# A change to a kernel

A Trainium2 kernel in raw Bass. Each change is traced through the code before it is run; then its result is given, and at the end why.

## The inputs

From the reference program:

~~~python
D_MODEL = 1024
BATCH = 1
SEQ = 1024
DEPTH = 2
NUM_MIXERS = 3
HEAD_DIM = 128
D_INNER = 2 * D_MODEL
MEM_HEADS = 4
MEM_LEN = 256
MIX_HEADS = D_INNER // HEAD_DIM - MEM_HEADS
A_KV_HEADS = MIX_HEADS // 3
A_GROUP = MIX_HEADS // A_KV_HEADS
A_WINDOW = 128
B_GROUPS = ((128, 1), (512, 4), (2048, 16))
NA_ROWS = 8
NA_COLS = 16
GRID_W = 64
ROPE_THETA = 500000.0
ROPE_DIMS = HEAD_DIM // 4
LN_EPS = 1e-5
ALPHA = (2 * DEPTH) ** 0.25
BETA = (8 * DEPTH) ** -0.25
NEG_INF = -1e30
N_A = len(range(0, DEPTH, NUM_MIXERS))
N_B = len(range(1, DEPTH, NUM_MIXERS))
N_C = len(range(2, DEPTH, NUM_MIXERS))
SPLIT_A = (MIX_HEADS * HEAD_DIM, A_KV_HEADS * HEAD_DIM, A_KV_HEADS * HEAD_DIM, MEM_HEADS * HEAD_DIM, D_INNER)
SPLIT_B = (len(B_GROUPS) * MIX_HEADS * HEAD_DIM, MIX_HEADS * HEAD_DIM, MIX_HEADS * HEAD_DIM, MEM_HEADS * HEAD_DIM, D_INNER)
SPLIT_C = (MIX_HEADS * HEAD_DIM, MIX_HEADS * HEAD_DIM, MIX_HEADS * HEAD_DIM, MEM_HEADS * HEAD_DIM, D_INNER)
def setup_inputs(seed: int = 0) -> dict:
    key = jax.random.key(seed)
    ks = jax.random.split(key, 12)
    nrm = jax.random.normal
    f32 = jnp.float32
    x = nrm(ks[0], (BATCH, SEQ, D_MODEL), f32)
    mem = nrm(ks[1], (BATCH, MEM_LEN, D_MODEL), f32)
    w_in_a = nrm(ks[2], (N_A, D_MODEL, sum(SPLIT_A)), f32) * D_MODEL ** -0.5
    sink_a = nrm(ks[3], (N_A, MIX_HEADS), f32)
    w_in_b = nrm(ks[4], (N_B, D_MODEL, sum(SPLIT_B)), f32) * D_MODEL ** -0.5
    w_in_c = nrm(ks[5], (N_C, D_MODEL, sum(SPLIT_C)), f32) * D_MODEL ** -0.5
    rpb_c = nrm(ks[6], (N_C, MIX_HEADS, 2 * NA_ROWS - 1, 2 * NA_COLS - 1), f32) * 0.1
    w_mkv = nrm(ks[7], (DEPTH, D_MODEL, 2 * MEM_HEADS * HEAD_DIM), f32) * D_MODEL ** -0.5
    w_out = nrm(ks[8], (DEPTH, D_INNER, D_MODEL), f32) * (D_INNER ** -0.5 * BETA)
    ln_g = 1.0 + 0.05 * nrm(ks[9], (DEPTH, D_MODEL), f32)
    ln_b = 0.02 * nrm(ks[10], (DEPTH, D_MODEL), f32)
    return {"x": x, "mem": mem, "w_in_a": w_in_a, "sink_a": sink_a, "w_in_b": w_in_b,
            "w_in_c": w_in_c, "rpb_c": rpb_c, "w_mkv": w_mkv, "w_out": w_out,
            "ln_g": ln_g, "ln_b": ln_b}
def setup_inputs(seed=0):
    import zlib
    import numpy as np
    out = dict(_drawn_inputs(seed))
    spreads = {}
    factors = {'mem': 3.847, 'sink_a': 8.0, 'w_mkv': 3.595}
    for name, (base, spread) in spreads.items():
        noise = np.random.default_rng([zlib.crc32(name.encode()), seed]).standard_normal(out[name].shape)
        drawn = base * np.exp(spread * noise) if base else spread * noise
        out[name] = __import__('jax').numpy.asarray(drawn.astype(out[name].dtype))
    for name, factor in factors.items():
        out[name] = (out[name] * factor).astype(out[name].dtype)
    return out
~~~

## The kernel

This version passes the check below. Parts that the changes do not touch are left out, as marked.

~~~python
from contextlib import ExitStack
import numpy as np
import concourse.bass as bass
from concourse import mybir
F32 = mybir.dt.float32
F32R = mybir.dt.float32r
ALU = mybir.AluOpType
ACT = mybir.ActivationFunctionType
P = 128
D = 1024
L = 1024
MEM = 256
DH = 128
HEADS = 12
# ... lines 15 to 18 left out
DEPTH = 2
ALPHA = (2 * DEPTH) ** 0.25
LN_EPS = 1e-5
ROPE = DH // 4
# ... lines 23 to 26 left out
HALF = 512
TILES = L // P
NE = D_INNER // P
# ... lines 30 to 37 left out
B_Q, B_K = 0, 3 * HEADS * DH
B_V = B_K + HEADS * DH
# ... lines 40 to 42 left out
STEPS = 4 * PRODUCTS
PAIRS = (20, 40)
FIRST_PAIR = (0, 20)
# ... lines 46 to 49 left out
OUT_STAGE = (LAYER_STAGE[0] + PRODUCTS * PAIRS[0], LAYER_STAGE[1] + PRODUCTS * PAIRS[1])
STAGES = OUT_STAGE[1] + OUT_STAGES
LAYER_LOAD = (MKV_STAGES, MKV_STAGES + 4 * PAIRS[0] + OUT_STAGES)
OUT_LOAD = (LAYER_LOAD[0] + 4 * PAIRS[0], LAYER_LOAD[1] + 4 * PAIRS[1])
LOADS = OUT_LOAD[1] + OUT_STAGES
RAW, RING, AHEAD = 6, 4, 3
# ... lines 56 to 62 left out
def stage_of(g, j):
    layer = layer_of(g)
    return LAYER_STAGE[layer] + PRODUCTS * (g - FIRST_PAIR[layer]) + j
def load_of(g, m):
    layer = layer_of(g)
    return LAYER_LOAD[layer] + 4 * (g - FIRST_PAIR[layer]) + m
# ... lines 69 to 71 left out
    for layer in range(DEPTH):
# ... lines 73 to 78 left out
def landed_value(load):
    return 16 * (load // RAW + 1)
class Dest:
    def __init__(self, buf, kind, rot=0, order=1):
        self.buf, self.kind, self.rot, self.order = buf, kind, rot, order
        self.rope = kind in ("k", "q")
        self.factor = -SCALE if kind in ("q", "m") else 1.0
    def pieces(self, h):
        first = h * HALF
        if self.order > 1 or first >= self.rot:
            return [(first - self.rot, first, HALF)]
        return [(0, self.rot, HALF - self.rot), (L - self.rot, 0, self.rot)]
    def views(self, h, parts=P):
        buf = self.buf[0:parts, :]
        if self.order > 1:
            d, n = self.order, HALF // self.order
            return [(buf.rearrange("p (r n) -> p r n", r=d)[:, :, h * n:(h + 1) * n],
                     lambda v: v.rearrange("p (n r) -> p r n", r=d))]
        def taker(a, n):
            return lambda v: v[:, a:a + n]
        return [(buf[:, at:at + n], taker(t - h * HALF, n)) for at, t, n in self.pieces(h)]
class Pair:
    def __init__(self, g, first, second, columns):
# ... lines 102 to 110 stand in the diff
        if gates == [1]:
            self.gates = [(1, 1, 21, 22), (1, 0, 29, 30)]
        elif gates == [0, 1]:
# ... lines 114 to 116 left out
class Job:
    def __init__(self, start, tiles, order, values, out, group=0, sink=None, whole=True, stat=0,
                 needs=()):
        self.start, self.tiles, self.order, self.values, self.out = start, tiles, order, values, out
        self.group, self.sink, self.whole, self.stat = group, sink, whole, stat
        self.needs = dict(needs)
        self.number = 0
# ... lines 124 to 129 left out
def dilated(v, d):
    return v.rearrange("p (n r) -> p r n", r=d)
def encoder(nc, x, mem, w_in_a, sink_a, w_in_b, w_mkv, w_out, ln_g, ln_b,
            rope_cos, rope_sin, mask_a, mask_b, mask_w, mask_b2, identity, out):
    ctx = ExitStack()
    with ctx:
        def sb(name, shape, dt=F32):
            return ctx.enter_context(nc.sbuf_tensor(name, shape, dt))
        def sem(name):
            return ctx.enter_context(nc.semaphore(name))
# ... lines 140 to 145 left out
        raw = sb("raw", [P, RAW, HALF])
        sums = sb("sums", [P, 2, HALF])
        ring = sb("ring", [P, RING, 2, HALF], F32R)
        trig = sb("trig", [P, 2, L])
        cosb, sinb = trig[0:ROPE, 0], trig[0:ROPE, 1]
# ... lines 151 to 157 left out
        m_b, m_w, m_b2 = masks[:, 0:2 * P], masks[:, 2 * P:4 * P], masks[:, 4 * P:5 * P]
# ... lines 159 to 161 left out
        low, zsum = soft[:, 0], soft[:, 1]
# ... lines 163 to 165 left out
        work = sb("work", [P, WORDS])
# ... lines 167 to 191 left out
        b_k, b_k16, b_v = at(2048, L), at(3072, L), at(4096, L)
        wT = at(4096, 3 * HALF).rearrange("p (g n) -> p g n", g=3)
        b_v16, b_vbuf = at(5632, L), [at(6656, L), at(7680, L)]
        b_pT = [at(8704 + 256 * b, 256) for b in range(2)]
        b_o0 = [at(9216, L), at(10240, L)]
        b_o = [None, at(11264, L), at(12288, L)]
        b_gate = at(13312, L)
        b_s = [at(16384 + 256 * b, 256) for b in range(3)]
        bank = [ctx.enter_context(nc.psum_tensor(f"bank{i}", [P, HALF], F32)) for i in range(8)]
        PB, SB, TB, OB = bank[0:2], bank[2:4], bank[4:6], bank[6:8]
# ... lines 202 to 214 left out
        consts = sem("consts")
# ... lines 216 to 218 left out
        raw_in = [sem(f"raw_in{s}") for s in range(RAW)]
        s1_done = sem("s1_done")
        s2_done = sem("s2_done")
        s3_done = sem("s3_done")
        s4_done = sem("s4_done")
        w_hi = sem("w_hi")
        w_lo = sem("w_lo")
# ... lines 226 to 245 left out
        rope_turned = sem("rope_turned")
        rope_mul = sem("rope_mul")
        rope_done = sem("rope_done")
        k16_done = sem("k16_done")
# ... lines 250 to 252 left out
        s_ready = sem("s_ready")
        s_free = sem("s_free")
# ... lines 255 to 258 left out
        o_free = sem("o_free")
# ... lines 260 to 262 left out
        stored = {name: sem(f"stored_{name}") for name in ("o0", "o1", "o2", "o3", "vb0", "q0")}
        spilled = sem("spilled")
        mq_in = sem("mq_in")
        soft_rows_done = sem("soft_rows_done")
        soft_out = sem("soft_out")
# ... lines 268 to 274 stand in the diff
        y_full = [sem("y_full0"), sem("y_full1")]
        y_hi = sem("y_hi")
        y_lo = sem("y_lo")
# ... lines 278 to 291 left out
        pairs = []
        def add_pair(w, c0, d0, c1, d1):
            pairs.append(Pair(len(pairs), d0, d1, (w, c0, c1)))
# ... lines 295 to 306 left out
        add_pair(w_in_a[0], A_MQ + DH, Dest(mq_a[1], "m"), A_G + (HEADS - 1) * DH, gate_a)
        add_pair(w_in_a[0], A_MQ + 2 * DH, Dest(mq_a[2], "m"), A_G + HEADS * DH, gate_a)
        add_pair(w_in_a[0], A_MQ + 3 * DH, Dest(mq_a[3], "m"), A_G + (HEADS + 1) * DH, gate_a)
        add_pair(w_in_a[0], A_G + (HEADS + 2) * DH, Dest(a_k[0], "g"), A_G + (HEADS + 3) * DH, gate_a)
        def b_col(g, i):
            return B_Q + (g * HEADS + i) * DH
        gate_b = Dest(b_gate, "g")
# ... lines 314 to 320 stand in the diff
            else:
                add_pair(w_in_b[0], b_col(2, i), q, B_G + (i - 1) * DH, gate_b)
        mq_b = [b_v16, b_q[0], b_q[1], b_k]
        add_pair(w_in_b[0], B_MQ + DH, Dest(mq_b[1], "m"), B_MQ + 2 * DH, Dest(mq_b[2], "m"))
        add_pair(w_in_b[0], B_MQ + 3 * DH, Dest(mq_b[3], "m"), B_G + (HEADS - 1) * DH, gate_b)
        mg_b = [b_q[2], b_k16, b_v16, b_gate]
        add_pair(w_in_b[0], B_G + HEADS * DH, Dest(mg_b[0], "g"),
                 B_G + (HEADS + 1) * DH, Dest(mg_b[1], "g"))
        add_pair(w_in_b[0], B_G + (HEADS + 2) * DH, Dest(mg_b[2], "g"),
                 B_G + (HEADS + 3) * DH, Dest(mg_b[3], "g"))
        def step_at(layer, pair, s):
            return STEPS * pair + s
        def pair_at(layer, T, offset):
            n, s = divmod(T - offset, STEPS)
            if s or not 0 <= n < PAIRS[layer]:
                return None
# ... lines 337 to 349 stand in the diff
                    gate_no[g, e, h] = len(gate_no)
        def landed(g, e, h):
            return ((c11_done, c12_done), (c21_done, c22_done))[e][h], g + 1
        def ready(g, e, h):
            if pairs[g].dests[e].rope:
                return rope_done, rope_no[g, e, h] + 1
            return landed(g, e, h)
        def a_tiles(q, k):
            tiles = []
            for t in range(TILES):
                lo, hi = max(t - 1, 0), min(t + 2, TILES)
                m0 = (lo - t + 1) * P
                tiles.append((q[:, t * P:(t + 1) * P], k[:, lo * P:hi * P], (hi - lo) * P,
                              m_a[:, m0:m0 + (hi - lo) * P],
                              [(b, (b - lo) * P) for b in range(lo, hi)]))
            return tiles
        def mem_tiles(q, k, zero):
            return [(q[:, t * P:(t + 1) * P], k, MEM, zero, [(0, 0), (1, P)])
# ... lines 368 to 381 stand in the diff
                                      [(2 * r, 0), (2 * r + 1, P)]))
            else:
                for t in range(TILES):
                    cols = slice(t * P, (t + 1) * P)
                    tiles.append((q[:, cols], b_k16[:, cols], P, m_b2, [(t, 0)]))
            return tiles
        def chunks_of(v):
            return lambda c: v[:, c * P:(c + 1) * P]
        jobs, outcomes, fills = ([], []), ([], []), ({}, {})
# ... lines 391 to 395 left out
        def add_outcome(layer, number, o, gate, gate_pair, e, t1, t0, t_store, name, head=None):
# ... lines 397 to 402 left out
        A_ORDER = (5, 6, 7, 4, 3, 2, 1, 0)
        MEM_ORDER = (4, 5, 6, 7, 0, 1, 2, 3)
        for u in range(KV):
            for j in range(GROUP):
                h, gk, gq = u * GROUP + j, 4 * u, 4 * u + 1 + j
                job = add_job(0, 4 * u + 2 + j, 2, tiles=a_tiles(a_q[h % 2], a_k[u % 2]),
                              order=A_ORDER, values=chunks_of(a_vbuf), out=a_o[j], sink=h,
                              stat=h % 3,
# ... lines 411 to 413 left out
                T0 = step_at(0, gp, 0)
                add_outcome(0, h, a_o[j], a_gate, gp, 1, T0 + 31, T0 + 32, T0 + 33, f"o{j}")
            first = step_at(0, 4 * u + 2, 0)
# ... lines 417 to 420 left out
        for i, (pair, s) in enumerate(((17, 2), (17, 18), (18, 6), (19, 2))):
# ... lines 422 to 428 left out
            T0 = step_at(0, (17, 18, 19, 19)[i], 0)
# ... lines 430 to 434 left out
        for i in range(HEADS):
# ... lines 436 to 439 left out
            job = add_job(1, 3 * i + 2, 2, tiles=b_tiles(0), order=(4, 5, 6, 3, 2, 1, 0, 7),
                          values=chunks_of(b_vbuf[0]), out=b_o0[parity], group=0, whole=False,
                          stat=0, needs={0: [ready(pa, 0, 0), ready(pb, 0, 1)],
# ... lines 443 to 469 left out
        for i, (pair, s) in enumerate(((37, 18), (38, 6), (38, 22), (39, 10))):
# ... lines 471 to 490 left out
        for layer in range(DEPTH):
# ... lines 492 to 502 left out
        for layer in range(DEPTH):
# ... lines 504 to 515 left out
        def tile_count(job, n):
            return job.number * TILES + n
# ... lines 518 to 523 left out
        def turned_views(dest, h):
            b = turned[0:ROPE, :]
            if dest.order > 1:
                return [(b.rearrange("p (r n) -> p r n", r=dest.order), dest.views(h, ROPE)[0][1])]
            return [(take(b), take) for _, take in dest.views(h, ROPE)]
# ... lines 529 to 534 left out
        def s_view(layer, b, n, sink=False):
            if layer == 1:
                return b_s[b][:, 0:n]
            return a_s[b][:, 0 if sink else 1:1 + n]
        def p_view(layer, b, n, sink=False):
# ... lines 540 to 596 left out
        for load in range(RAW, LOADS):
            loads_behind.setdefault(last_stage(load - RAW), []).append(load)
        @block.sync
        def _(sp):
# ... lines 601 to 685 left out
            def exchange(T):
                for i in range(HEADS):
                    s = T - step_at(1, 3 * i + 5, 0)
                    if s == 0:
                        stat = x_no[1, step_at(1, 3 * i + 4, 22), "stat"]
                        sp.wait_ge(t_free, stat + 1)
                        for src, dst in soft_places(soft_rows_of(i)):
                            nc.sync.dma_start(dst, src).then_inc(soft_out, 16)
                        sp.wait_ge(soft_out, 16 * PLACES * (i + 1))
# ... lines 695 to 702 left out
                    if s == 16:
                        sp.wait_ge(comb, 11 * (i + 1))
                        nc.sync.dma_start(weight_dram.rearrange("g (b m) -> b g m", b=BLOCKS),
                                          weight).then_inc(weight_out, 16)
                    if s == 18:
                        sp.wait_ge(weight_out, 16 * (i + 1))
                        if i < HEADS - 1:
                            sp.wait_ge(v16_done, i + 2)
                        else:
# ... lines 712 to 719 stand in the diff
                                  ).then_inc(weight_in, 16)
            def memory_b(T):
                if T == step_at(1, 3, 2):
                    sp.wait_ge(c22_done, FIRST_PAIR[1] + 3)
                    sp.wait_ge(c21_done, FIRST_PAIR[1] + 3)
                    nc.sync.dma_start(mq_dram, b_gate).then_inc(spilled, 16)
                if T == step_at(1, 37, 4):
                    sp.wait_ge(t_free, x_no[1, step_at(1, 37, 2), "fill"] + 1)
                    sp.wait_ge(spilled, 16)
                    nc.sync.dma_start(b_v16, mq_dram).then_inc(mq_in, 16)
                if T == step_at(1, 36, 14):
                    sp.wait_ge(y_done, y_ready(1, HEADS - 2))
                    load_memory(1, 0, kv_b[0])
                if T == step_at(1, 37, 2):
                    sp.wait_ge(pv_done, tile_count(jobs[1][3 * HEADS - 2], TILES - 1) + 1)
# ... lines 735 to 762 left out
            def out_projection(layer, residual, dst):
# ... lines 764 to 790 left out
                for t in range(TILES - VECTOR_ROWS):
                    sp.wait_ge(ln_done, layer * (TILES - VECTOR_ROWS) + t + 1)
                    nc.sync.dma_start(dst[t], rows[:, t, :]).then_inc(rows_out, 16)
                for t in range(TILES - VECTOR_ROWS, TILES):
                    sp.wait_ge(ln_done_v, layer * VECTOR_ROWS + t - (TILES - VECTOR_ROWS) + 1)
# ... lines 796 to 801 left out
            sp.wait_ge(rows_out, 16 * TILES * DEPTH)
        @block.gpsimd
        def _(pool):
            nc.gpsimd.memset(m_0, 0.0).then_inc(consts, 1)
            nc.gpsimd.memset(power[:, 0:1], LN_EPS).then_inc(consts, 1)
# ... lines 807 to 859 stand in the diff
                        n = layer * TILES + t
                        pool.wait_ge(ln_aggr, n + 1)
                        nc.gpsimd.tensor_tensor(rstd[:, t, 0:1], mv[:, t, 1:2], power[:, 0:1],
                                                ALU.add).then_inc(ln_eps, 1)
# ... lines 864 to 866 left out
                        if h == 1:
                            pool.wait_ge(ln_rstd, n + 1)
                            nc.gpsimd.tensor_tensor(rstd[:, t, 0:1], mv[:, t, 0:1],
                                                    rstd[:, t, 1:2], ALU.mult).then_inc(ln_mean, 1)
                            m = layer * 4 + t - 4
                            pool.wait_ge(ln_mean, 2 * m + 1)
                            nc.gpsimd.tensor_tensor(rstd[:, t, 0:1], rstd[:, t, 0:1],
                                                    power[:, 2:3], ALU.mult).then_inc(ln_mean, 1)
                    for t in range(4 * h, 4 * h + 4 - (VECTOR_ROWS if h == 1 else 0)):
                        pool.wait_ge(ln_scaled, layer * TILES + t + 1)
# ... lines 877 to 886 stand in the diff
        def _(pe):
            def rows_to_columns(number, source, ready=None):
                if ready is not None:
                    pe.wait_ge(*ready)
                if number >= BANKS_X:
                    pe.wait_ge(xt_lo, number - BANKS_X + 1)
# ... lines 893 to 896 left out
            def x_group(layer, j, i):
                n = 4 * layer + i + 1
                if j in (0, 5):
                    wait_rows(pe, layer, i)
                    ready = None
                elif j == 3:
                    wait_rows(pe, layer, 4 + i)
                    ready = None
                else:
                    ready = {1: t1_done, 2: t2_done, 4: t3_done, 6: t4_done}[j], n
# ... lines 907 to 916 left out
            def product_begins(g, j):
                layer = layer_of(g)
                first = g == FIRST_PAIR[layer]
# ... lines 920 to 940 left out
            def fill(layer, T):
                waits, sources, _, _ = fills[layer][T]
# ... lines 943 to 950 left out
            def scores(layer, job, n):
                q, k, size, _, _ = job.tiles[job.order[n]]
# ... lines 953 to 1103 left out
        def _(act):
# ... lines 1105 to 1143 left out
            def last_part(g):
                dest = pairs[g].dests[1]
# ... lines 1146 to 1151 left out
            def fill(layer, T):
                _, sources, vbuf, first = fills[layer][T]
# ... lines 1154 to 1156 left out
            def transposed(layer, job, n):
                x_n, count = x_of_tile(layer, job, n), tile_count(job, n)
                cols = len(job.tiles[job.order[n]][4]) * P
# ... lines 1160 to 1171 left out
            def exponential(layer, job, n):
                t, count = job.order[n], tile_count(job, n)
                size, sink = job.tiles[t][2], job.sink is not None
                act.wait_ge(s_free, count + 1)
                nc.scalar.activation(p_view(layer, count % 3, size, sink),
                                     s_view(layer, count % 3, size, sink), ACT.Exp,
                                     bias=low[:, job.stat, t:t + 1], scale=-1.0,
                                     accum_out=zsum[:, job.stat, t:t + 1]).then_inc(exp_done, 1)
# ... lines 1180 to 1195 left out
            def output_half(job, n):
# ... lines 1197 to 1199 left out
                act.wait_ge(pv_done, tile_count(job, n) + 1)
                for src, dst in placed(job, job.done[n]):
                    cp = nc.scalar.copy(dst, src)
                cp.then_inc(o_free, 1)
            def values_in_runs(i):
                g = FIRST_PAIR[1] + 3 * i + 1
                act.wait_ge(c22_done, g + 1)
# ... lines 1207 to 1212 stand in the diff
                act.wait_ge(c22_done, g + 1)
                if gate_no[key]:
                    act.wait_ge(gate_done, gate_no[key])
                nc.scalar.activation(r5, pairs[g].dests[e].buf[:, h * HALF:(h + 1) * HALF], ACT.Tanh,
# ... lines 1217 to 1220 left out
            def y_tile(layer, q):
                n, slot = layer * 2 * NE + q, q % 2
                act.wait_ge(y_full[slot], 16 * (layer * NE + q // 2 + 1))
                if q == 0:
                    act.wait_ge(*product_done(FIRST_PAIR[layer] + PAIRS[layer] - 1, 2))
                if q >= 2:
                    act.wait_ge(*finished(OUT_STAGE[layer] + 2 * (q - 2) + 1))
                nc.scalar.copy(y_split[:, slot, 0, :], y_raw[:, slot, :]).then_inc(y_hi, 1)
            def run(layer):
                for T in steps(layer):
                    pair = pair_at(layer, T, 4)
                    if pair is not None:
                        first_part(pair.g, 0, 0, r1_done)
                    pair = pair_at(layer, T, 8)
                    if pair is not None:
                        fifth_part(layer, pair.g)
                    pair = pair_at(layer, T, 12)
                    if pair is not None:
                        first_part(pair.g, 1, 2, r2_done)
                    pair = pair_at(layer, T, STEPS)
# ... lines 1241 to 1259 left out
                    if due is not None and due[1] in due[0].done:
                        output_half(*due)
                    if T in tanh_at[layer]:
                        squashed(tanh_at[layer][T])
                    if T == products(layer) - 3:
                        y_tile(layer, 0)
                    if layer == 1:
# ... lines 1267 to 1272 stand in the diff
                for i in range(4):
                    columns_hi(i, mem_cols[:, 0, 4 * (i % 2):4 * (i % 2) + 4,
                                           (i // 2) * P:(i // 2 + 1) * P])
                for n in range(AHEAD):
                    split_hi(n)
                for n in range(MKV_STAGES):
                    block = n // 2
                    head, kv = block // 2, block % 2
# ... lines 1281 to 1283 left out
                    if n % 4 == 1:
                        act.wait_ge(*finished(n))
                        nc.scalar.copy(mem_vT[head % 2], PB[0][:, 0:MEM]).then_inc(mk_free, 1)
                    if n % 4 == 3:
                        if head >= 2:
                            act.wait_ge(mkv_out[head % 2], 16 * (head // 2))
                        act.wait_ge(mv_ready, head + 1)
# ... lines 1291 to 1315 left out
        def _(dve):
            def two(dst, a, b, op):
                return nc.vector.scalar_tensor_tensor(out=dst, in0=a, scalar=1.0, in1=b,
                                                      op0=ALU.mult, op1=op)
            def split_lo(n):
                src, _ = source(n)
                dve.wait_ge(w_hi, n + 1)
                two(ring[:, n % RING, 1, :], src, ring[:, n % RING, 0, :].bitcast(F32),
                    ALU.subtract).then_inc(w_lo, 1)
                due = pair_product(n)
                if due is not None and due[1] in (0, 1, 3):
                    {0: first_sum, 1: second_sum, 3: third_sum}[due[1]](due[0])
            def quarter(g, m):
                load = load_of(g, m)
                dve.wait_ge(raw_in[load % RAW], landed_value(load))
                return raw[:, load % RAW]
# ... lines 1332 to 1338 stand in the diff
                two(sums[:, 0], sums[:, 0], quarter(g, 2), ALU.subtract).then_inc(s2_done, 1)
# ... lines 1340 to 1345 stand in the diff
                    ALU.subtract).then_inc(xt_lo, 1)
            def x_group(layer, j, i):
                cols = slice(i * P, (i + 1) * P)
                columns_lo(x_number(layer, j, i), xs[:, j, 1, :, cols], xs[:, j, 0, :, cols])
            def token_sums(layer, i):
                wait_rows(dve, layer, i)
                wait_rows(dve, layer, 4 + i)
                two(t1_rows[:, i, :], rows[:, 4 + i, 0:HALF], rows[:, i, 0:HALF], ALU.subtract).then_inc(t1_done, 1)
            def second_token_sums(layer, i):
                dve.wait_ge(t1_done, 4 * layer + i + 1)
                two(t2_rows[:, i, :], rows[:, 4 + i, HALF:D], t1_rows[:, i, :], ALU.subtract).then_inc(t2_done, 1)
# ... lines 1357 to 1364 left out
            def summed(g, e, h, j, bank_, before, done):
                dest = pairs[g].dests[e]
# ... lines 1367 to 1373 left out
            swap = [(i + ROPE // 2) % ROPE for i in range(ROPE)]
            def turn(key):
                g, e, h = key
                dest = pairs[g].dests[e]
                dve.wait_ge(*landed(g, e, h))
                if rope_no[key]:
                    dve.wait_ge(rope_done, rope_no[key])
# ... lines 1381 to 1386 stand in the diff
                dve.wait_ge(rope_mul, rope_no[key] + 1)
                for (view, _), (b, _) in zip(dest.views(h, ROPE), turned_views(dest, h)):
                    add = two(view, view, b, ALU.add)
                add.then_inc(rope_done, 1)
            def gated(key):
                g, e, h = key
                half = pairs[g].dests[e].buf[:, h * HALF:(h + 1) * HALF]
                dve.wait_ge(tanh_done, gate_no[key] + 1)
                nc.vector.scalar_tensor_tensor(out=half, in0=r5, scalar=1.0, in1=half, op0=ALU.add,
                                               op1=ALU.mult).then_inc(gate_done, 1)
            def sink_columns(job):
                if job.number:
                    dve.wait_ge(exp_done, TILES * job.number)
                for b in range(3):
                    nc.vector.tensor_copy(a_s[b][:, 0:1], sinks_neg[:, job.sink:job.sink + 1])
            def mask(layer, job, n):
                t, count = job.order[n], tile_count(job, n)
                size, m = job.tiles[t][2:4]
                dve.wait_ge(s_ready, count + 1)
# ... lines 1406 to 1415 stand in the diff
                nc.vector.reciprocal(zinv[:, job.stat, t:t + 1], zsum[:, job.stat, t:t + 1]
                                     ).then_inc(zinv_done, 1)
                p = p_view(layer, count % 3, job.tiles[t][2])
                dve.wait_ge(zinv_done, m + 1)
                nc.vector.tensor_scalar(p, p, zinv[:, job.stat, t:t + 1], None, ALU.mult
# ... lines 1421 to 1442 left out
            def weights_end(i):
                n = 11 * i
                dve.wait_ge(comb_exp, i + 1)
                nc.vector.tensor_tensor(z_tok, weight, z_tok, ALU.mult).then_inc(comb, 1)
# ... lines 1447 to 1450 left out
                nc.vector.tensor_tensor(w_sum, w_sum, z_tok[:, 2, :], ALU.add).then_inc(comb, 1)
                dve.wait_ge(comb, n + 9)
                nc.vector.reciprocal(w_sum, w_sum).then_inc(comb, 1)
                dve.wait_ge(comb, n + 10)
                nc.vector.scalar_tensor_tensor(out=weight, in0=weight, scalar=0.5,
# ... lines 1456 to 1483 stand in the diff
                dve.wait_ge(o_free, 2 * job.number + 2)
                nc.vector.scalar_tensor_tensor(out=o[:, cols], in0=o[:, cols], scalar=0.5,
                                               in1=gate[:, cols], op0=ALU.mult, op1=ALU.mult
                                               ).then_inc(y_done, 1)
            def y_tile(layer, q):
                slot = q % 2
                dve.wait_ge(y_hi, layer * 2 * NE + q + 1)
                two(y_split[:, slot, 1, :], y_raw[:, slot, :], y_split[:, slot, 0, :].bitcast(F32),
                    ALU.subtract).then_inc(y_lo, 1)
            def run(layer):
                for T in steps(layer):
                    pair = pair_at(layer, T, 16)
                    if pair is not None:
                        summed(pair.g, 0, 1, 3, PB[1 - pair.g % 2], r2_done, c12_done)
                    pair = pair_at(layer, T, 20)
# ... lines 1499 to 1504 left out
                    pair = pair_at(layer, T, 24)
                    if pair is not None:
                        summed(pair.g, 0, 0, 5, PB[1 - pair.g % 2], r1_done, c11_done)
                    if T < STEPS and T % 4 == 0:
# ... lines 1509 to 1513 left out
                                x_group(layer, op, i)
                        if layer == 1 and T == 0:
# ... lines 1516 to 1521 stand in the diff
                    due = tile_at(layer, T, LAG_MASK)
                    if due is not None:
                        mask(layer, *due)
                    due = tile_at(layer, T, LAG_NORM)
                    if due is not None and due[0].whole:
# ... lines 1527 to 1536 stand in the diff
                            if s == 11:
                                weights_begin(i)
# ... lines 1539 to 1545 stand in the diff
                    if T in y_at[layer]:
                        output(layer, T)
                    if T == products(layer) - 2:
                        y_tile(layer, 0)
            def memory_projection():
                for i in range(4):
                    part = slice(4 * (i % 2), 4 * (i % 2) + 4)
                    cols = slice((i // 2) * P, (i // 2 + 1) * P)
# ... lines 1554 to 1556 left out
                for n in range(MKV_STAGES):
# ... lines 1558 to 1562 left out
                    if 8 <= n < 12:
                        second_token_sums(0, n - 8)
                    if 12 <= n < 16:
# ... lines 1566 to 1571 stand in the diff
                dve.wait_ge(sink_done, 1)
            def out_projection(layer):
                def stage_pair(q):
# ... lines 1575 to 1581 left out
                def add(h, b):
                    t, cols = 4 * h + b // 2, slice((b % 2) * HALF, (b % 2 + 1) * HALF)
# ... lines 1584 to 1586 left out
                    nc.vector.scalar_tensor_tensor(out=rows[:, t, cols], in0=rows[:, t, cols],
                                                   scalar=ALPHA, in1=BB[b][:, :],
                                                   op0=ALU.mult, op1=ALU.add).then_inc(z_free, 1)
# ... lines 1590 to 1598 left out
                def norm(t):
# ... lines 1600 to 1607 left out
                    two(rows[:, t, :], rows[:, t, :], g_row, ALU.mult).then_inc(ln_scaled, 1)
                    if t >= TILES - VECTOR_ROWS:
                        dve.wait_ge(ln_scaled, layer * TILES + t + 1)
                        two(rows[:, t, :], rows[:, t, :], b_row, ALU.add).then_inc(ln_done_v, 1)
# ... lines 1612 to 1629 left out
                for b in range(8):
                    add(1, b)
                    if b % 2 == 1:
                        statistics(4 + b // 2)
                    if b == 2 and n + AHEAD < STAGES:
# ... lines 1635 to 1640 stand in the diff
            run(0)
            out_projection(0)
            run(1)
            out_projection(1)
def shape_constants():
    half = ROPE // 2
# ... lines 1647 to 1664 left out
def kernel(**inputs):
# ... lines 1666 to 1671 left out
    for name, a in {**given, **shape_constants()}.items():
        arrays[f"in_{name}"] = a
        args.append(nc.dram_tensor(f"in_{name}", a.shape, mybir.dt.from_np(a.dtype),
                                   kind="ExternalInput").ap())
    args.append(nc.dram_tensor("out_0", (1, L, D), F32, kind="ExternalOutput").ap())
# ... lines 1677 to 1679 left out
~~~

## The check

Each version is built for the chip and then run in the instruction-level simulator with its race detector on. The run must end, and the outputs must be finite and agree with the reference within bounds. A version can fail by a data race, a semaphore race, a deadlock, NaN or inf, wrong values, a read of memory that it has not written, or a refusal by the build. The simulator fills memory that was never written with NaN and refuses most reads of bytes that still belong to an earlier tile.

## Change 1, to the kernel above

~~~diff
--- before.py
+++ after.py
@@ -102,9 +102,9 @@
         self.g, self.dests, self.columns = g, (first, second), columns
         ropes = [e for e in range(2) if self.dests[e].rope]
         if ropes == [0]:
-            self.ropes = [(0, 1, 17, 23), (0, 0, 25, 32)]
+            self.ropes = [(0, 1, 17), (0, 0, 25)]
         elif ropes == [0, 1]:
-            self.ropes = [(0, 1, 17, 23), (1, 1, 24, 30), (0, 0, 31, 37), (1, 0, 38, 44)]
+            self.ropes = [(0, 1, 17), (1, 1, 21), (0, 0, 25), (1, 0, 29)]
         else:
             self.ropes = []
         gates = [e for e in range(2) if self.dests[e].kind == "g"]
@@ -268,7 +268,6 @@
         soft_back = sem("soft_back")
         comb = sem("comb")
         comb_exp = sem("comb_exp")
-        comb_pool = sem("comb_pool")
         mixed = sem("mixed")
         weight_out = sem("weight_out")
         weight_in = sem("weight_in")
@@ -314,7 +313,7 @@
         for i in range(HEADS):
             add_pair(w_in_b[0], b_col(0, i), Dest(b_q[0], "q", rot=W_B),
                      b_col(1, i), Dest(b_q[1], "q", rot=4 * W_B))
-            add_pair(w_in_b[0], B_K + i * DH, Dest(b_k, "k"), B_V + i * DH, Dest(b_v, "v"))
+            add_pair(w_in_b[0], B_K + i * DH, Dest(b_k, "k", order=4), B_V + i * DH, Dest(b_v, "v"))
             q = Dest(b_q[2], "q", order=16)
             if i == 0:
                 add_pair(w_in_b[0], b_col(2, i), q, B_MQ, Dest(b_gate, "m"))
@@ -337,13 +336,13 @@
             return pairs[FIRST_PAIR[layer] + n]
         def steps(layer):
             return range(STEPS * PAIRS[layer] + TAIL)
-        rope_no, gate_no, tanh_no = {}, {}, {}
-        ropes_at, rope_ends_at, tanh_at, gates_at = ([{}, {}] for _ in range(4))
+        rope_no, gate_no = {}, {}
+        ropes_at, tanh_at, gates_at = ([{}, {}] for _ in range(3))
         for layer in range(DEPTH):
             for g in range(FIRST_PAIR[layer], FIRST_PAIR[layer] + PAIRS[layer]):
                 T0 = step_at(layer, g - FIRST_PAIR[layer], 0)
-                for e, h, turn, end in pairs[g].ropes:
-                    ropes_at[layer][T0 + turn] = rope_ends_at[layer][T0 + end] = (g, e, h)
+                for e, h, turn in pairs[g].ropes:
+                    ropes_at[layer][T0 + turn] = (g, e, h)
                     rope_no[g, e, h] = len(rope_no)
                 for e, h, tanh, mul in pairs[g].gates:
                     tanh_at[layer][T0 + tanh] = gates_at[layer][T0 + mul] = (g, e, h)
@@ -368,14 +367,15 @@
                     for t in range(TILES)]
         def b_tiles(g):
             q, tiles = b_q[g], []
+            kd = b_k.rearrange("p (r n) -> p r n", r=4)
             if g == 0:
                 for t in range(TILES - 1):
-                    tiles.append((q[:, t * P:(t + 1) * P], b_k[:, t * P:(t + 2) * P], 2 * P, m_b,
+                    tiles.append((q[:, t * P:(t + 1) * P], kd[:, :, 32 * t:32 * t + 64], 2 * P, m_b,
                                   [(t, 0), (t + 1, P)]))
-                ends = b_k.rearrange("p (t n) -> p t n", n=P)[:, 0:TILES:TILES - 1, :]
+                ends = b_k.rearrange("p (r t n) -> p r t n", r=4, t=TILES)[:, :, 0:TILES:TILES - 1, :]
                 tiles.append((q[:, L - P:L], ends, 2 * P, m_w, [(0, 0), (TILES - 1, P)]))
             elif g == 1:
-                qd, kd = dilated(q, 4), dilated(b_k, 4)
+                qd = dilated(q, 4)
                 for r in range(4):
                     for e, m in enumerate((m_b, m_w)):
                         tiles.append((qd[:, r, e * P:(e + 1) * P], kd[:, r, :], 2 * P, m,
@@ -712,8 +712,7 @@
                             sp.wait_ge(pv_done, tile_count(jobs[1][3 * HEADS], TILES - 1) + 1)
                         load_weights(0)
                     if s == 29:
-                        sp.wait_ge(mixed, 8 * i + 2)
-                        sp.wait_ge(comb_pool, 2 * i + 1)
+                        sp.wait_ge(mixed, 10 * i + 3)
                         load_weights(1)
             def load_weights(h):
                 nc.sync.dma_start(wT, weight_dram[:, h * HALF:(h + 1) * HALF].partition_broadcast(P)
@@ -807,53 +806,12 @@
             nc.gpsimd.memset(power[:, 1:2], -0.5).then_inc(consts, 1)
             nc.gpsimd.memset(power[:, 2:3], -1.0).then_inc(consts, 1)
             pool.wait_ge(consts, 4)
-            def fourth_sum(g):
-                load = load_of(g, 3)
-                pool.wait_ge(s2_done, g + 1)
-                pool.wait_ge(raw_in[load % RAW], landed_value(load))
-                if g > 0:
-                    pool.wait_ge(w_lo, stage_of(g - 1, 3) + 1)
-                nc.gpsimd.tensor_tensor(sums[:, 1], raw[:, load % RAW], sums[:, 0], ALU.subtract
-                                        ).then_inc(s4_done, 1)
-            def rotate(key):
-                g, e, h = key
-                dest = pairs[g].dests[e]
-                pool.wait_ge(rope_turned, rope_no[key] + 1)
-                for view, take in dest.views(h, ROPE):
-                    nc.gpsimd.tensor_tensor(view, view, take(cosb[:, h * HALF:(h + 1) * HALF]),
-                                            ALU.mult)
-                for view, take in turned_views(dest, h):
-                    mul = nc.gpsimd.tensor_tensor(view, view, take(sinb[:, h * HALF:(h + 1) * HALF]),
-                                                  ALU.mult)
-                mul.then_inc(rope_mul, 1)
-            def keys_in_runs(i):
-                pool.wait_ge(*ready(FIRST_PAIR[1] + 3 * i + 1, 0, 0))
-                if i > 0:
-                    pool.wait_ge(s_ready, tile_count(jobs[1][3 * i - 1], TILES - 1) + 1)
-                nc.gpsimd.tensor_copy(b_k16.rearrange("p (r n) -> p r n", r=16), dilated(b_k, 16)
-                                      ).then_inc(k16_done, 1)
-            def mix(i, h):
-                pool.wait_ge(weight_in, 16 * (2 * i + h + 1))
-                pool.wait_ge(o_free, 2 * jobs[1][3 * i + 2].number + 2)
-                o = b_o[2][:, h * HALF:(h + 1) * HALF]
-                nc.gpsimd.tensor_tensor(o, o, wT[:, 2, :], ALU.mult).then_inc(comb_pool, 1)
             def run(layer):
                 for T in steps(layer):
                     if layer == 1:
-                        for i in range(HEADS):
-                            s = T - step_at(1, 3 * i + 5, 0)
-                            if s in (26, 35):
-                                mix(i, (s - 26) // 9)
-                            if T == step_at(1, 3 * i + 2, 6):
-                                keys_in_runs(i)
                         if T == step_at(1, 37, 0):
                             pool.wait_ge(s_free, tile_count(jobs[1][3 * HEADS - 2], TILES - 1) + 1)
                             nc.gpsimd.memset(m_b, 0.0).then_inc(zeroed, 1)
-                    pair = pair_at(layer, T, 23)
-                    if pair is not None and pair.g + 1 < FIRST_PAIR[layer] + PAIRS[layer]:
-                        fourth_sum(pair.g + 1)
-                    if T in ropes_at[layer]:
-                        rotate(ropes_at[layer][T])
             def norms(layer):
                 for h in range(2):
                     for t in range(4 * h, 4 * h + 4):
@@ -877,10 +835,8 @@
                         nc.gpsimd.tensor_tensor(rows[:, t, :], rows[:, t, :], b_row,
                                                 ALU.add).then_inc(ln_done, 1)
             pool.wait_ge(const_in, 16 * 5)
-            fourth_sum(0)
             run(0)
             norms(0)
-            fourth_sum(FIRST_PAIR[1])
             run(1)
             norms(1)
         @block.tensor
@@ -1207,6 +1163,11 @@
                 act.wait_ge(c21_done, g + 1)
                 nc.scalar.copy(b_v16.rearrange("p (r n) -> p r n", r=16), dilated(b_v, 16)
                                ).then_inc(v16_done, 1)
+            def keys_in_runs(i):
+                act.wait_ge(*ready(FIRST_PAIR[1] + 3 * i + 1, 0, 0))
+                nc.scalar.copy(b_k16.rearrange("p (a b m) -> p a b m", a=4, b=4),
+                               b_k.rearrange("p (b m a) -> p a b m", a=4, b=4)
+                               ).then_inc(k16_done, 1)
             def squashed(key):
                 g, e, h = key
                 act.wait_ge(*landed(g, e, h))
@@ -1267,6 +1228,8 @@
                         for i in range(HEADS):
                             if T == step_at(1, 3 * i + 2, 7):
                                 values_in_runs(i)
+                            if T == step_at(1, 3 * i + 2, 23):
+                                keys_in_runs(i)
                             if T == step_at(1, 3 * i + 5, 12):
                                 exponentials(i)
             def memory_projection():
@@ -1332,7 +1295,6 @@
             def first_sum(g):
                 if g > 0:
                     dve.wait_ge(w_lo, stage_of(g - 1, 2) + 1)
-                    dve.wait_ge(s4_done, g)
                 two(sums[:, 0], quarter(g, 0), quarter(g, 1), ALU.add).then_inc(s1_done, 1)
             def second_sum(g):
                 dve.wait_ge(w_lo, stage_of(g, 1) + 1)
@@ -1340,6 +1302,11 @@
             def third_sum(g):
                 dve.wait_ge(s1_done, g + 1)
                 two(raw[:, load_of(g, 0) % RAW], quarter(g, 2), quarter(g, 0), ALU.subtract).then_inc(s3_done, 1)
+            def fourth_sum(g):
+                if g > 0:
+                    dve.wait_ge(w_lo, stage_of(g - 1, 3) + 1)
+                dve.wait_ge(s2_done, g + 1)
+                two(sums[:, 1], quarter(g, 3), sums[:, 0], ALU.subtract).then_inc(s4_done, 1)
             def columns_lo(number, dst, hi):
                 dve.wait_ge(xt_hi, number + 1)
                 two(dst, XB[number % BANKS_X][:, :].rearrange("p (k n) -> p k n", k=4), hi.bitcast(F32),
@@ -1381,6 +1348,16 @@
                 for (view, _), (b, _) in zip(dest.views(h, ROPE), turned_views(dest, h)):
                     sh = nc.vector.stream_shuffle(b, view, swap)
                 sh.then_inc(rope_turned, 1)
+            def by_cosine(key):
+                g, e, h = key
+                dve.wait_ge(rope_turned, rope_no[key] + 1)
+                for view, take in pairs[g].dests[e].views(h, ROPE):
+                    two(view, view, take(cosb[:, h * HALF:(h + 1) * HALF]), ALU.mult)
+            def by_sine(key):
+                g, e, h = key
+                for b, take in turned_views(pairs[g].dests[e], h):
+                    mul = two(b, b, take(sinb[:, h * HALF:(h + 1) * HALF]), ALU.mult)
+                mul.then_inc(rope_mul, 1)
             def turn_ends(key):
                 g, e, h = key
                 dest = pairs[g].dests[e]
@@ -1406,10 +1383,12 @@
                 if layer == 1 and job.whole:
                     dve.wait_ge(zeroed, 1)
                 start = 3.0e38 if job.sink is None else sinks_neg[:, job.sink:job.sink + 1]
-                nc.vector.tensor_tensor_reduce(s_view(layer, count % 3, size),
-                                               SB[count % 2][:, 0:size], m, 1.0, start, ALU.add,
-                                               ALU.min, low[:, job.stat, t:t + 1]
-                                               ).then_inc(s_free, 1)
+                s, raw_s = s_view(layer, count % 3, size), SB[count % 2][:, 0:size]
+                if layer == 1 and job.group == 0 and not job.whole:
+                    raw_s = raw_s.rearrange("p (r n) -> p n r", r=4)
+                    s, m = (v.rearrange("p (n r) -> p n r", r=4) for v in (s, m))
+                nc.vector.tensor_tensor_reduce(s, raw_s, m, 1.0, start, ALU.add, ALU.min,
+                                               low[:, job.stat, t:t + 1]).then_inc(s_free, 1)
             def normalise(layer, job, n):
                 t, count, m = job.order[n], tile_count(job, n), norm_count(job, n)
                 dve.wait_ge(exp_done, count + 1)
@@ -1456,28 +1435,26 @@
                                                in1=for_groups(w_sum), op0=ALU.mult, op1=ALU.mult
                                                ).then_inc(comb, 1)
             def mix(i, h, part):
-                cols, n = slice(h * HALF, (h + 1) * HALF), 8 * i + 4 * h
-                o0, o1, o2 = (o[:, cols] for o in (b_o0[i % 2], b_o[1], b_o[2]))
-                if part == 0:
-                    dve.wait_ge(weight_in, 16 * (2 * i + h + 1))
-                    dve.wait_ge(o_free, 2 * jobs[1][3 * i + 2].number + 2)
-                    two(o0, o0, wT[:, 0, :], ALU.mult).then_inc(mixed, 1)
-                elif part == 1:
-                    two(o1, o1, wT[:, 1, :], ALU.mult).then_inc(mixed, 1)
-                elif part == 2:
+                cols, n = slice(h * HALF, (h + 1) * HALF), 10 * i + 5 * h
+                o = [o[:, cols] for o in (b_o0[i % 2], b_o[1], b_o[2])]
+                if part < 3:
+                    if part == 0:
+                        dve.wait_ge(weight_in, 16 * (2 * i + h + 1))
+                        dve.wait_ge(o_free, 2 * jobs[1][3 * i + 2].number + 2)
+                    two(o[part], o[part], wT[:, part, :], ALU.mult).then_inc(mixed, 1)
+                elif part == 3:
                     dve.wait_ge(mixed, n + 2)
-                    two(o0, o0, o1, ALU.add).then_inc(mixed, 1)
+                    two(o[0], o[0], o[1], ALU.add).then_inc(mixed, 1)
                 else:
-                    dve.wait_ge(comb_pool, 2 * i + h + 1)
-                    dve.wait_ge(mixed, n + 3)
-                    two(o0, o0, o2, ALU.add).then_inc(mixed, 1)
+                    dve.wait_ge(mixed, n + 4)
+                    two(o[0], o[0], o[2], ALU.add).then_inc(mixed, 1)
             def output(layer, T):
                 number, h = y_at[layer][T]
                 _, o, gate, g, e, _, _, _, head = outcomes[layer][number]
                 cols = slice(h * HALF, (h + 1) * HALF)
                 dve.wait_ge(gate_done, gate_no[g, e, h] + 1)
                 if head is not None:
-                    dve.wait_ge(mixed, 8 * head + 4 * h + 4)
+                    dve.wait_ge(mixed, 10 * head + 5 * h + 5)
                     two(o[:, cols], o[:, cols], gate[:, cols], ALU.mult).then_inc(y_done, 1)
                     return
                 job = jobs[layer][number if layer == 0 else number + 2 * HEADS]
@@ -1516,6 +1493,9 @@
                             for i in range(4):
                                 token_sums(1, i)
                                 second_token_sums(1, i)
+                    pair = pair_at(layer, T, 23)
+                    if pair is not None and pair.g + 1 < FIRST_PAIR[layer] + PAIRS[layer]:
+                        fourth_sum(pair.g + 1)
                     for job in jobs[layer]:
                         if job.sink is not None and job.start == T:
                             sink_columns(job)
@@ -1527,10 +1507,9 @@
                         normalise(layer, *due)
                     if T < products(layer) and T % 4 == 2:
                         split_lo(LAYER_STAGE[layer] + T // 4 + AHEAD)
-                    if T in rope_ends_at[layer]:
-                        turn_ends(rope_ends_at[layer][T])
-                    if T in ropes_at[layer]:
-                        turn(ropes_at[layer][T])
+                    for part, rotary in enumerate((turn, by_cosine, by_sine, turn_ends)):
+                        if T - part in ropes_at[layer]:
+                            rotary(ropes_at[layer][T - part])
                     if layer == 1:
                         for i in range(HEADS):
                             s = T - step_at(1, 3 * i + 5, 0)
@@ -1539,7 +1518,7 @@
                             if s == 14:
                                 weights_end(i)
                             for h, first in ((0, 26), (1, 35)):
-                                if first <= s < first + 4:
+                                if first <= s < first + 5:
                                     mix(i, h, s - first)
                     if T in gates_at[layer]:
                         gated(gates_at[layer][T])
@@ -1566,6 +1545,7 @@
                         third_token_sums(0, n - 12)
                     if 16 <= n < 20:
                         fourth_token_sums(0, n - 16)
+                fourth_sum(0)
                 dve.wait_ge(const_in, 16 * 5)
                 nc.vector.tensor_scalar(sinks_neg[:, :], sinks[:, :], -1.0, None, ALU.mult
                                         ).then_inc(sink_done, 1)
@@ -1635,6 +1615,7 @@
                         split_lo(n + AHEAD)
                 if n + 1 + AHEAD < STAGES:
                     split_lo(n + 1 + AHEAD)
+                    fourth_sum(FIRST_PAIR[1])
                 for t in range(4, TILES):
                     norm(t)
             memory_projection()
~~~

### Trace

1. Hunks in order.
   - `Pair.ropes`: end times dropped; starts become 17, 25 or 17, 21, 25, 29.
   - Semaphore `comb_pool` removed.
   - `b_k` dest gets `order=4`.
   - `rope_ends_at` and `tanh_no` dropped.
   - `b_tiles`: keys read through `kd`, an (r n) view of `b_k`.
   - sync, s 29: waits `mixed >= 10*i + 3`.
   - Pool loses `fourth_sum`, `rotate`, `keys_in_runs`, `mix`.
   - ACT gains `keys_in_runs` at step 23 (`b_k16`, `k16_done`).
   - DVE: `first_sum` loses the `s4_done` wait and `fourth_sum` arrives (`sums[:, 1]`).
   - DVE gains `by_cosine` and `by_sine`; `mask` reorders group 0; `mix` has five parts.
   - `output` waits `10 * head + 5 * h + 5`.
   - `fourth_sum` call sites: step 23, after the memory projection, and in `out_projection`.

2. Does the new `b_k` layout reach every reader? With order 4, `views` puts token 4n+r at column 256r+n; half h covers n = 128h..128h+127, so half 1 still holds tokens 512..1023. Group 0 tile t reads `kd[:, :, 32 * t:32 * t + 64]`, tokens 128t..128t+255, into PSUM column 64r+n'. Tile 4 touches tokens 512..767, half 1 only, matching the printed need `ready(pb, 0, 1)`. The wrapping tile views (r t n) with n = 32 and takes t = 0 and 7, giving column 64r+32t'+n.

3. `mask` reads the bank as `p (r n) -> p n r` and writes `s` as `p (n r) -> p n r`, so score column 4n'+r is token 128t+4n'+r. For the last tile, 4(32t'+n)+r = 128t'+4n+r, so both blocks are in natural order. `m` uses the same view. The condition picks `group == 0 and not job.whole`; memory jobs keep the plain path because `mask` treats them as `whole`. One input is PSUM and one SBUF, which the Trainium skill's PSUM page permits for VectorE, and the output is fp32 in SBUF. Group 1 takes `kd[:, r, :]`, tokens congruent to r mod 4, the same set as `dilated(b_k, 4)` gave.

4. `keys_in_runs`: source column 256b+4m+a is token 4(4m+a)+b = 16m+4a+b. The destination run is 4a+b, index m. That is token%16 and token//16, as `dilated(b_k, 16)` gave. Each side has three free dims; the moving operand of the wrapping tile has three as well. ACT may read and write SBUF.

5. `keys_in_runs` moved and lost the wait on `s_ready` of job 3i-1. Are the previous head's reads of `b_k16` done? Exchange for head i-1 uses the stat transpose at step (3i+1, 22), so the exponentials of job 3i-1 belong by then, ahead of (3i+2, 23) on ACT. `exponential` waits `s_free`, which `mask` increments after waiting `s_ready`, which follows the PE read. For i = 0 the old code had no extra wait either, and the `ready` wait is kept. The job start line is left out, but the stat step fixes the order.
   - `ready` needs the rope of pair 3i+1, half 0: turn at 25, end at 28, i.e. (3i+2, 0), before step 23.
   - The next write of `b_k` is pair 3i+4, where `first_part` on ACT at step 4 raises `r1_done`, and `summed` takes `r1_done` and `r2_done`. For `summed`, those come later on ACT's queue than the copy.

6. Rotary. For four ropes, turns at 17, 21, 25, 29 take parts T..T+3, so ends fall at 20, 24, 28, 32 and never overlap. The numbering follows the same order. Landing: `c12` is summed at 16 and `c11` at 24; the gate entries place a tanh that needs `c22` at 21 and one that needs `c21` at 29, so 21 and 29 are not ahead of the landing.
   - `by_cosine` waits `rope_turned`, so the shuffle's read of `view` and write of `turned` are complete; `by_sine` follows it.
   - `turn_ends` waits `rope_mul`, raised only by the last sine multiply. Does that cover the cosine write? The Trainium skill calls the VectorE queue strict FIFO, and says the next op starts only when the pipe is empty unless it is not held; the sine's completion therefore follows the cosine's.
   - `cosb` and `sinb` are covered by DVE's `const_in` wait before `run(0)`.

7. `fourth_sum(g+1)` at step 23 of pair g. The split for stage (g, 3) is at step 2 of pair g (T//4 + 3), so the `w_lo` wait is met. Stage (g+1, 1) is split at T = 22 (5+3 = 7+1), and `second_sum` follows it, so `s2_done` precedes step 23. The next user on DVE, stage (g+1, 3), comes at step 2 of the next pair. Pair 0: splits in the memory loop reach MKV_STAGES+2, past `second_sum(0)`. `s4_done` counts 1, then 19 from `run(0)`, then pair 20 as 21; counts match.
   - Without the `s4_done` wait, does `first_sum` overwrite `sums[:, 0]` under `fourth_sum`? It waits `w_lo` for stage (g-1, 2), except for g = 1 and g = 21 split at step 26 of pair g-2, after `fourth_sum(g-1)` at 23 on the same queue. That increment closes it; for g = 1 and g = 21 DVE's waits for `sink_done` and `ln_scaled` do.

8. `fourth_sum(FIRST_PAIR[1])` in `out_projection(0)` now sits before `norm(4..7)`. Could the load it needs be issued only after sync waits on those norms? Load LAYER_LOAD[1]+3 follows load LAYER_LOAD[1]-3, an output-stage weight, through `loads_behind`. That stage is three before the layer, so its release falls among the output stages, while the row stores come after them. The sync lines 764 to 790 are left out. In `out_projection(1)` the guard `n + 1 + AHEAD < STAGES` is false.

9. `mix`: h = 0, i = 0 raises `mixed` to 1..5; part 3 waits 2, part 4 waits 4. h = 1 uses 6..10. For i = 11, n = 110 and 115. Sync's 10i+3 means all three reads of `wT` for h = 0 are complete before `load_weights(1)`. Part 2 runs at s = 28, before s = 29; h = 1 starts at 35.
   - `output` waits 10i+5 and 10i+10. The last parts are at s = 30 and 39, one later than before. For h = 0 the gate multiply of heads 0 to 10 is at 30, so their output cannot be earlier than 30, and `mix` precedes it inside the step. For h = 1 the output step is left out; were it 38, DVE would wait on itself.

10. Pool now has only memsets and norms; its `zeroed` memset keeps its `s_free` wait. No printed wait still names `comb_pool`.

11. Weighing: no printed line yields a failure. The riskiest new access is ACT's write of `b_k16`, closed by `act.wait_ge(s_free, count + 1)` in the earlier exponentials. The open points are the unseen output step for h = 1 and the sync load order in step 8, both possible deadlocks. The forecast is a pass.

Verdict before the run: it passes the check (chance of passing: 80 in 100).

### Result

The version failed with a data race.

~~~text
RaceCondition: Single-core race (core 0)
READ(work) without proper synchronization with prior op WRITE(work) which is Pool instruction #5, but this READ is only synchronized with Pool instructions through #4.
Prior Instruction I-1447 :  PL Memset out=[dt.float32@work_set+16896:[[17152, 128], [1, 256]]] mode=Const constant=0  update:S[consts]++1
Current Instruction I-21959 : DVE TENSOR_TENSOR_REDUCE_ADD_MIN wait:S[s_ready]>=97 out=[dt.float32@work_set+9217:[[17152, 128], [1, 256]], dt.float32@soft_set+28:[[64, 128], [1, 1]]] in=[dt.float32@bank2_set:[[512, 128], [1, 256]], dt.float32@work_set+16896:[[17152, 128], [1, 256]], 300000000000000000000000000000000000000, 1] isa_opcode=174 verify=True op_name=TENSOR_TENSOR_REDUCE_ADD_MIN rd1_en=True subdim=0 shape=CustomDveShape.TTSS imm2=0.0 row=1 perf_max=0 stateful=False 
~~~

## Trying a fix

The prior write is Pool's memset of `m_0`, at word 16896 of `work`. The current DVE read is `mask`: `s_ready>=97` is `tile_count` 96, tile 0 of job 12. Layer 0's twelve head jobs are 0 to 11, so this is its first memory job, likely with `m_0` as its zero mask. Before the change, DVE waited on Pool's `s4_done` and `rope_mul`, raised after `pool.wait_ge(consts, 4)`, which covered the memset. The change moved `fourth_sum` and `rotate` off Pool, so those waits no longer order DVE behind Pool. DVE has to wait for the memset itself. `consts` counts four memsets; waiting for 4 beside DVE's `const_in` wait, before `run(0)`, covers all masks, any DVE read of `power`, and layer 1's scores in `b_s[2]`, on the same words.

~~~diff
--- before.py
+++ after.py
@@ -1547,4 +1547,5 @@
                         fourth_token_sums(0, n - 16)
                 fourth_sum(0)
+                dve.wait_ge(consts, 4)
                 dve.wait_ge(const_in, 16 * 5)
                 nc.vector.tensor_scalar(sinks_neg[:, :], sinks[:, :], -1.0, None, ALU.mult
~~~

Pool raises `consts` four times at its start and waits for nothing before that, so the new wait cannot deadlock and no printed increment goes uncounted. It orders the memset of `m_0` before every mask on DVE. The remaining risk is a later fault that this one hid: the unseen output step for the second half of `mix`, the load behind `fourth_sum(FIRST_PAIR[1])`, or another order that rested on Pool's former work. Chance of passing: 82 in 100.

The patched version passed the check.

The run confirms that the missing order was the fault and that the check finds no other behind it; the patched version was not run on a chip. The patch cures the fault and gives up no part of the change. The lines that give job 12 its mask are left out, but the message shows its read on the very words that the memset wrote. The try's "tile 0" is place 0 in the job's order, the `n` of `tile_count`, and not necessarily `t` = 0. The wait could also stand in `mask`, as `zeroed` does, before the first job that reads `m_0`.

## Why change 1 failed

The deciding rule comes from the message and the Trainium skill's overview: engines are ordered only through semaphores. What protected the read before was indirect: VectorE's waits for Pool's sums and rotations met increments that followed `pool.wait_ge(consts, 4)`. On a chip the order is equally missing, but the memset stands first in the kernel's Pool block and the read comes twelve jobs later, so harm is possible in principle and improbable (not run).

The trace in hindsight. Step 10 stopped short. "Pool now has only memsets and norms" is true, and it checked the `zeroed` memset and that no wait still named `comb_pool`, but it never asked who reads `m_0` and which wait orders that reader behind Pool. Step 11's "no printed line yields a failure" fell with it, and its list of open points left out the start-up memsets.

Step 6 verified DVE's `const_in` wait for `cosb` and `sinb`, yet no step asked the same of `consts`. Step 7 examined the lost `s4_done` wait only for the reuse of `sums[:, 0]`. Listing every printed DVE wait whose increment remains on Pool would have shown none before layer 0's memory jobs.

Step 6 also argued loosely from the pipe emptying between VectorE ops. The skill's VectorE page denies that draining makes a same-engine read-after-write safe; it credits a semaphore or one intervening op, and here `turn_ends` waits for `rope_mul`, which the sine multiply behind the cosine's raises. The possible deadlocks of steps 8 and 9 do not occur in the simulator: the patched version keeps those lines and passes.

To carry over. When a change moves work off an engine, list the semaphores that engine no longer raises, and for each engine that waited on them find what earlier reads and writes, such as start-up memsets, those waits also ordered; each that conflicts with a later access needs another chain of waits.
